# A change to a kernel

A Trainium2 kernel in Tile. Each change is traced through the code before it is run; then its result is given, and at the end why.

## The inputs

From the reference program:

~~~python
D_MODEL = 1024
BATCH = 1
SEQ = 2048
DEPTH = 1
HEAD_DIM = 64
N_HEADS_TOTAL = D_MODEL // HEAD_DIM
N_ATT_HEADS = N_HEADS_TOTAL // 2
N_RWKV_HEADS = N_HEADS_TOTAL - N_ATT_HEADS
ATT_WIDTH = N_ATT_HEADS * HEAD_DIM
RWKV_WIDTH = N_RWKV_HEADS * HEAD_DIM
MIX_WIDTH = ATT_WIDTH + RWKV_WIDTH
ROPE_DIM = HEAD_DIM // 4
ROPE_THETA = 500000.0
DILATED_PATTERNS = ((128, 1), (512, 4), (2048, 16))
SEQ_ALIGN = functools.reduce(math.lcm, [w for w, _ in DILATED_PATTERNS])
DECAY_LORA = 64
AAA_LORA = 64
GATE_LORA = 128
ATT_COLS = 3 * ATT_WIDTH
SHIFT_COLS = 3 * RWKV_WIDTH + DECAY_LORA + AAA_LORA + GATE_LORA
IN_COLS = ATT_COLS + SHIFT_COLS
FFN_HIDDEN = -(-8 * D_MODEL // (3 * 256)) * 256
ALPHA = (2.0 * DEPTH) ** 0.25
BETA = (8.0 * DEPTH) ** -0.25
LN_EPS = 1e-5
GN_EPS = 64e-5
L2_EPS = 1e-6
DECAY_SCALE = math.exp(-0.5)
kernel_name = 'hymba_dilated_attn_rwkv7_deepnorm'
~~~

The reference program's inputs, by name, type and shape:

~~~text
x: float32 [1, 2048, 1024]
positions: int32 [1, 2048]
w_in: float32 [1, 1024, 3328]
w_out: float32 [1, 1024, 1024]
mu_shift: float32 [1, 1792]
w0: float32 [1, 512]
w_decay_up: float32 [1, 64, 512]
a0: float32 [1, 512]
w_aaa_up: float32 [1, 64, 512]
w_gate_up: float32 [1, 128, 512]
k_k: float32 [1, 512]
k_a: float32 [1, 512]
r_k: float32 [1, 8, 64]
gn_g: float32 [1, 512]
gn_b: float32 [1, 512]
ln_mix_g: float32 [1, 1024]
ln_mix_b: float32 [1, 1024]
w_ffn_gate: float32 [1, 1024, 2816]
w_ffn_up: float32 [1, 1024, 2816]
w_ffn_down: float32 [1, 2816, 1024]
ln_ffn_g: float32 [1, 1024]
ln_ffn_b: float32 [1, 1024]
~~~

## The kernel

This version passes the check below. Parts that the changes do not touch are left out, as marked.

~~~python
import math
from contextlib import ExitStack
import numpy as np
import concourse.bass as bass
import concourse.tile as tile
from concourse import mybir
F32 = mybir.dt.float32
F32R = mybir.dt.float32r
I32 = mybir.dt.int32
U32 = mybir.dt.uint32
AF = mybir.ActivationFunctionType
ALU = mybir.AluOpType
AX = mybir.AxisListType
PSUM = bass.MemoryType.PSUM
DRAM = bass.MemoryType.DRAM
T = 2048
D = 1024
NQ = 4
UT = 256
NU = T // UT
NCU = UT // 128
QT = 512
KT = D // 128
AW = 512
# ... lines 25 to 28 left out
NH = FH // 128
WK, WB, WR, WN, IO = 2, 3, 4, 1, 4
FREE0, FREE1 = 14, 96
ALPHA = 2.0 ** 0.25
# ... lines 33 to 38 left out
_IN = [
    ("x", (1, T, D)), ("positions", (1, T)), ("w_in", (1, D, 3328)), ("w_out", (1, D, D)),
    ("mu_shift", (1, RWC)), ("w0", (1, 512)), ("w_decay_up", (1, 64, 512)), ("a0", (1, 512)),
    ("w_aaa_up", (1, 64, 512)), ("w_gate_up", (1, 128, 512)), ("k_k", (1, 512)), ("k_a", (1, 512)),
    ("r_k", (1, 8, 64)), ("gn_g", (1, 512)), ("gn_b", (1, 512)), ("ln_mix_g", (1, D)),
# ... lines 44 to 50 stand in the diff
    _CO[_n] = (_o, _o + _w)
    _o += _w
CWID = _o
def _constants():
    p = np.arange(128)
    c = np.zeros((128, CWID), np.float32)
    def put(name, a):
        lo, hi = _CO[name]
        c[:, lo:lo + a.shape[1]] = a
    put("ident", np.eye(128))
    s, t1 = p[:, None], np.arange(129)[None, :] - 1
    put("tri", ((s > 63) & (s <= t1)).astype(np.float32) - ((s > t1) & (s <= 63)).astype(np.float32))
    q, k = p[:, None], p[None, :]
# ... lines 64 to 76 stand in the diff
    arrays = {}
    for name, shape in _IN:
        a = np.asarray(inputs[name])
        assert a.shape == shape, name
        arrays[name] = a
    c, m = _constants()
    h = np.arange(8)[:, None] * 64
    part = [(h + np.arange(a, b)).ravel() for a, b in ((0, 8), (8, 16), (16, 32), (32, 48), (48, 64))]
    order = np.concatenate(part)
    arrays.update(x_t=arrays["x"][0].T, cst=c, msk=m.reshape(128, -1),
# ... lines 87 to 92 stand in the diff
    def __init__(self, tc, io):
        self.tc, self.nc, self.io = tc, tc.nc, io
        self.ctx = ExitStack()
        nc = self.nc
        dr = self.ctx.enter_context(tc.tile_pool(name="scratch", bufs=1, space=DRAM))
# ... lines 98 to 107 left out
        nc.sync.dma_start(self.c, io["cst"])
        self.ident = self.cst("ident")
    def cst(self, name):
        lo, hi = _CO[name]
        return self.c[:, lo:hi]
    def split(self, src, hi, lo, h_eng="act", l_eng="dve"):
        nc = self.nc
        if h_eng == "act":
            nc.scalar.copy(hi, src)
        elif h_eng == "pool":
            nc.gpsimd.tensor_copy(hi, src)
        else:
            nc.vector.tensor_copy(hi, src)
        e = nc.vector if l_eng == "dve" else nc.gpsimd
        e.tensor_tensor(lo, src, hi.bitcast(F32), op=ALU.subtract)
    def rope_tables(self):
        nc, tc = self.nc, self.tc
        with tc.tile_pool(name="rope", bufs=1) as p:
# ... lines 126 to 128 left out
            pos = self.io["positions"]
# ... lines 130 to 132 left out
            nc.vector.tensor_scalar(ang, ang, self.cst("invf"), None, op0=ALU.mult)
            parts, rest = [], TWO_PI
            for _ in range(3):
                e = math.floor(math.log2(rest)) - 6
                v = math.floor(rest / 2.0 ** e) * 2.0 ** e
                parts.append(v)
                rest -= v
            parts.append(rest)
# ... lines 141 to 164 left out
            def put(i, o):
                nc.sync.dma_start(self.cs_d[i].rearrange("f (g j) -> (f g) j", j=128), o)
# ... lines 167 to 173 left out
    def recurrent(self):
        nc, tc, io = self.nc, self.tc, self.io
        C = 128
        tri, e2 = self.cst("tri")[:, 0:129], self.cst("e2")
        with ExitStack() as es:
            def pool(name, bufs, **kw):
                return es.enter_context(tc.tile_pool(name=name, bufs=bufs, **kw))
# ... lines 181 to 188 left out
            rp = pool("rraw", 3)
            sm = pool("rsmall", 3)
            k1 = pool("rk1", 1)
# ... lines 192 to 194 left out
            cm = es.enter_context(tc.tile_pool(name="rcm", bufs=2, space=PSUM))
# ... lines 196 to 206 left out
            def rotate(y, Q, out):
                for a in range(4):
                    c0 = Q * QT + a * 128
# ... lines 210 to 230 left out
            def group(Q, kind, g):
                cols_ = slice(Q * QT, (Q + 1) * QT)
                w, c0 = {"r": (w_in, RW0 + g * 128), "v": (w_in, 2 * AW + g * 128),
# ... lines 234 to 236 left out
                for k0 in range(0, KT, WK):
                    wh = wp.tile([128, WK, 128], F32R, name="wrh", bufs=WB)
                    wl = wp.tile([128, WK, 128], F32R, name="wrl", bufs=WB)
                    raw = wp.tile([128, WK, 128], F32, name="wraw", bufs=WR)
                    nc.sync.dma_start(raw, w[128 * k0:128 * (k0 + WK), c0:c0 + 128].rearrange("(k p) c -> p k c", p=128))
                    self.split(raw, wh, wl, "act", "pool")
                    for i in range(WK):
# ... lines 244 to 247 left out
                        for a in range(WN):
                            p = slice(a * QT // WN, (a + 1) * QT // WN)
                            nc.tensor.matmul(y[:, p], wh[:, i], h[:, p], start=k == 0 and a == 0, stop=False)
                            nc.tensor.matmul(y[:, p], wh[:, i], l[:, p], start=False, stop=False)
                            nc.tensor.matmul(y[:, p], wl[:, i], h[:, p], start=False, stop=k == KT - 1 and a == WN - 1)
                if kind in "qk":
                    src = y
                    if g == 0:
                        yc = rp.tile([128, QT], F32, name="yc", bufs=1)
                        nc.scalar.copy(yc, y)
                        src = rp.tile([128, QT], F32, name="yq", tag="io", bufs=IO)
                        rotate(yc, Q, src)
                    h = rp.tile([128, QT], F32R, name="qh", tag="io", bufs=IO)
                    l = rp.tile([128, QT], F32R, name="ql", tag="io", bufs=IO)
                    if kind == "q":
                        nc.scalar.activation(h, src, AF.Copy, scale=-0.125)
                        nc.vector.scalar_tensor_tensor(l, src, -0.125, h.bitcast(F32), op0=ALU.mult, op1=ALU.subtract)
                        dsts = (self.q_d[:, 0:64], h), (self.q_d[:, 64:128], l)
                    else:
                        self.split(src, h, l)
# ... lines 268 to 274 left out
                else:
                    ys = rp.tile([128, QT], F32, name="ys", tag="io", bufs=IO)
                    nc.scalar.copy(ys, y)
                    if kind == "r":
                        nc.sync.dma_start(self.y_d[g * 128:(g + 1) * 128, 1 + Q * QT:1 + (Q + 1) * QT], ys)
                    else:
                        pool, tag = (mm, "mm") if at_[0] > FREE1 else (yp, "y")
                        t = pool.tile([128, 4, 128], F32, name="vt", tag=tag)
                        for a in range(4):
                            nc.tensor.transpose(t[:, a], ys[:, a * 128:(a + 1) * 128], self.ident)
                        vs = rp.tile([128, 4, 128], F32, name="vs", tag="io", bufs=IO)
                        nc.scalar.copy(vs, t)
                        nc.sync.dma_start(self.v_d[cols_, g * 128:g * 128 + 128].rearrange("(a p) c -> p a c", p=128), vs)
            def cols(name, n):
                t = k1.tile([128, n], F32, name="p_" + name)
# ... lines 290 to 296 stand in the diff
            TT_ = [(k2, k1)[i].tile([128, HC, 128], F32, name=f"TT{i}") for i in range(2)]
            GS = [k1.tile([128, 3, 128], F32, name=f"gs{i}") for i in range(8)]
            S = {hp: k1.tile([128, 128], F32, name=f"S{hp}") for hp in range(4)}
            tw = k1.tile([65, UT], F32, name="tw")
            prevfac = {}
            gsn = [0]
            def mixed(g, Q, out):
                raw = rp.tile([128, UT + 1], F32, name="raw")
                nc.sync.dma_start(raw, self.y_d[g * 128:(g + 1) * 128, Q * UT:(Q + 1) * UT + 1])
                nc.scalar.mul(out, raw[:, 1:], mu1[:, g:g + 1])
                nc.vector.scalar_tensor_tensor(out, raw[:, 0:UT], mu[:, g:g + 1], out, op0=ALU.mult, op1=ALU.add)
                return out
            def tmp(name, n=UT):
                return tp.tile([128, UT + NCU], F32, name=name, tag="t")[:, 0:n]
            def transposes(src):
                t = mm.tile([128, NCU, 128], F32, name="tr", tag="mm")
                for c in range(NCU):
                    nc.tensor.transpose(t[:, c], src[:, c * C:(c + 1) * C], self.ident)
                return t
            def prep(Q):
                u = dict(at=[], rt=[], bt=[], kt=[], fac=[])
                zl = mixed(12, Q, gp.tile([128, UT], F32, name="zl"))
                nc.scalar.activation(tw[0:64], zl[0:64], AF.Tanh)
                zg = mixed(13, Q, tmp("zg"))
                sg = gp.tile([128, UT], F32, name="sg", bufs=3)
                nc.scalar.activation(sg, zg, AF.Tanh, scale=0.5)
# ... lines 323 to 325 left out
                u["bs"] = bs = sm.tile([128, NCU, 8], F32, name="bs")
                th = []
                for c in range(NCU):
# ... lines 329 to 331 left out
                    nc.scalar.activation(t, pw, AF.Tanh, scale=0.5)
                    nc.gpsimd.tensor_scalar(t, t, 1.0, 1.0, op0=ALU.mult, op1=ALU.add)
                    th.append(t)
# ... lines 335 to 337 left out
            def pair(Q, hp, zl, th, u):
                pc = slice(hp * 128, hp * 128 + 128)
                one = slice(hp, hp + 1)
# ... lines 341 to 343 left out
                nc.scalar.copy(u["vn"][:, :, pc], transposes(zv))
                sq = tmp("sq")
                nc.scalar.activation(sq, zk, AF.Square, scale=kk_[:, one])
                pq = mm.tile([128, NCU, 2], F32, name="pq", tag="mm")
                for c in range(NCU):
                    nc.tensor.matmul(pq[:, c], sq[:, c * C:(c + 1) * C], e2, start=True, stop=True)
                nq = sm.tile([128, NCU, 2], F32, name="nq")
                nc.vector.tensor_scalar(nq, pq, L2_EPS * L2_EPS, None, op0=ALU.max)
                rn = sm.tile([128, NCU, 2], F32, name="rn")
                nc.gpsimd.tensor_tensor(rn, nq, mexp[:, 0:2 * NCU].rearrange("p (a b) -> p a b", a=NCU), op=ALU.pow)
# ... lines 354 to 361 stand in the diff
                Pi = tmp("Pi", 129 * NCU).rearrange("p (a b) -> p a b", a=NCU)
                pl = mm.tile([128, 2, 256], F32, name="pl", tag="mm")
                for c in range(NCU):
                    nc.tensor.matmul(pl[:, c, 0:129], th[c][:, pc], tri, start=True, stop=True)
                nc.scalar.activation(P, pl[:, :, 0:129], AF.Exp, scale=-0.5 * DSC)
                nc.scalar.activation(Pi, pl[:, :, 0:129], AF.Exp, scale=0.5 * DSC)
                pa = mm.tile([128, UT], F32, name="pa", tag="mm")
                nc.tensor.matmul(pa, wa[64:128, pc], zl[64:128], start=True, stop=True)
                ta = tmp("ta")
                nc.scalar.activation(ta, pa, AF.Tanh, bias=a0h[:, one], scale=0.5)
# ... lines 372 to 378 left out
                at = up.tile([128, UT], F32, name="at")
                nc.vector.tensor_tensor(v4(at), v4(kk), P[:, :, 0:128], op=ALU.mult)
                rt = up.tile([128, UT], F32, name="rt")
# ... lines 382 to 384 left out
                bt = up.tile([128, UT], F32, name="bt")
                nc.vector.scalar_tensor_tensor(v4(bt), v4(b1), -0.5, Pi[:, :, 1:129], op0=ALU.mult, op1=ALU.mult)
                kt = up.tile([128, UT], F32, name="kt")
# ... lines 388 to 391 left out
                for c in range(NCU):
                    nc.tensor.matmul(ps[:, c], rk[:, c * C:(c + 1) * C], e2, start=True, stop=True)
                nc.vector.tensor_copy(u["bs"][:, :, 2 * hp:2 * hp + 2], ps)
                fac = sm.tile([128, NCU], F32, name="fac", bufs=12)
                last = sm.tile([128, 1], F32, name="last", bufs=10)
# ... lines 397 to 403 left out
                for n, t in (("at", at), ("rt", rt), ("bt", bt), ("kt", kt), ("fac", fac)):
                    u[n].append(t)
            def invert_blocks(Q, u):
                TT = TT_[Q % 2]
                for hp in range(4):
                    for h in range(2):
                        rows = slice(64 * h, 64 * h + 64)
# ... lines 411 to 418 left out
                for b in range(4):
                    rows = slice(32 * b, 32 * b + 32)
# ... lines 421 to 438 left out
                for b in range(4):
                    rows = slice(32 * b, 32 * b + 32)
                    nc.sync.dma_start(TT[rows, :, rows], nd[1, :, b].rearrange("x c t -> c x t"))
                return nd
            def invert_merge(Q, nd):
                TT = TT_[Q % 2]
                for b in range(3):
                    rows = slice(32 * b, 32 * b + 32)
# ... lines 447 to 450 left out
                X = cm.tile([128, HC, 32], F32, name="X", tag="cm")
# ... lines 452 to 468 left out
                for q in range(HC // 8):
                    X = cm.tile([128, 8, 64], F32, name="X6", tag="cm")
# ... lines 471 to 479 left out
            def chunk_products(Q, c, hp, u):
# ... lines 481 to 488 left out
                for h in range(2):
                    rows = slice(64 * h, 64 * h + 64)
# ... lines 491 to 512 left out
                            nc.tensor.matmul(R[:, 2 * i:2 * i + 2].rearrange("p a b -> p (a b)"), u["at"][hp][:, cs], S[hp],
                                             start=True, stop=False)
# ... lines 515 to 660 left out
    def attention(self):
        nc, tc, io = self.nc, self.tc, self.io
        amask = self.cst("amask")
        with ExitStack() as es:
            def pool(name, bufs):
                return es.enter_context(tc.tile_pool(reuse_waits="tile", name=name, bufs=bufs))
            qk0 = pool("qk0", 2)
            sp = pool("sp2", 5)
            vp = pool("vp", 2)
            tp_ = pool("tp2", 6)
            mp = pool("mp", 2)
# ... lines 672 to 677 left out
            ps_c = es.enter_context(tc.tile_pool(reuse_waits="tile", name="ps_c", bufs=1, space=PSUM))
            def blocks(p):
                out = []
                for j in range(16):
                    if p == 0:
                        out.append((slice(128 * j, 128 * j + 128), slice(128 * max(j - 1, 0), 128 * j + 128), j > 0))
                    elif p == 1:
                        r, n = j // 4, j % 4
                        end = min(512 * (n + 1) + r, T)
                        out.append((slice(512 * n + r, end, 4), slice(512 * max(n - 1, 0) + r, end, 4), n > 0))
                    else:
                        out.append((slice(j, T, 16), slice(j, T, 16), False))
                return out
            def pair_loads(hp):
                Qs, Kh, Kl = [], [], []
                qk = (qk0, qk1)[hp % 2]
                for h in (2 * hp, 2 * hp + 1):
# ... lines 695 to 698 left out
                    for half in range(2):
                        rows = slice(half * 64, half * 64 + 64)
                        nc.sync.dma_start(a[rows].bitcast(F32), self.kh_d[h])
                        nc.sync.dma_start(b[rows].bitcast(F32), self.kl_d[h])
                    Qs.append(q)
                    Kh.append(a)
                    Kl.append(b)
                return Qs, Kh, Kl
            def load_v(hp, p):
                v = vp.tile([128, 16, 128], F32, name="v")
                cols = slice(hp * 128, hp * 128 + 128)
                if p == 0:
                    nc.sync.dma_start(v, self.v_d[:, cols].rearrange("(n j) c -> j n c", j=128))
                elif p == 1:
                    src = self.v_d[:, cols].rearrange("(n i r) c -> r i n c", i=128, r=4)
                    for r in range(4):
                        nc.sync.dma_start(v[:, 4 * r:4 * r + 4], src[r])
# ... lines 716 to 722 stand in the diff
                per = 4 if p == 2 else 2
                w = 128 if p == 2 else 256
                bl = blocks(p)
                probs = {}
                def scores(j0):
                    for h in range(2):
                        s = ps_s.tile([128, per, w], F32, name="s")
                        e = sp.tile([128, per, w], F32, name="e")
                        for i in range(per):
                            j = j0 + i
                            qsl, ksl, prev = bl[j]
                            c0 = 0 if (prev or p == 2) else 128
                            nc.tensor.matmul(s[:, i, c0:], Qs[h][:, qsl], Kh[h][:, ksl], start=True, stop=False)
# ... lines 736 to 744 stand in the diff
                    for h in range(2):
                        t = ps_t.tile([128, 4, 128], F32, name="t")
                        used = []
                        for b in range(per):
                            kb = b0 + b
                            todo = [(kb, 128 if p != 2 else 0, 2 * b if p != 2 else b)]
                            if p != 2 and kb + 1 < 16 and bl[kb + 1][2]:
                                todo.append((kb + 1, 0, 2 * b + 1))
                            for j, c, slot in todo:
                                e, i = probs[h, j]
                                nc.tensor.transpose(t[:, slot], e[:, i, c:c + 128], self.ident)
                                used.append(slot)
                        n = max(used) + 1
                        ts = tp_.tile([128, 4, 128], F32, name="ts")
                        if h == 0:
                            nc.scalar.copy(ts[:, :n], t[:, :n])
                        else:
                            nc.vector.tensor_copy(ts[:, :n], t[:, :n])
                        out.append(ts)
                    return out
                def gather(J, pT):
                    acc = ps_o.tile([128, 4, 128], F32, name="acc")
                    q0 = 4 * J
                    def mm(kb, slot, n, qs, start, stop):
                        for h in range(2):
                            rows = slice(64 * h, 64 * h + 64)
                            nc.tensor.matmul(acc[rows, qs:qs + n], v[:, kb, rows], pT[kb // per][h][:, slot:slot + n],
# ... lines 772 to 802 left out
                else:
                    scores(0)
                    for i in range(8):
                        if i < 7:
                            scores(2 * i + 2)
                        pT[i] = transposed(2 * i)
# ... lines 809 to 841 stand in the diff
                nc.vector.reciprocal(ls, ls)
                nc.vector.tensor_tensor(w, w, ls[:, None, :].to_broadcast([128, 3, 32]), op=ALU.mult)
                if True:
                    ft = ps_c.tile([96, 128], F32, name="ft", tag="cv")
                    nc.tensor.transpose(ft, w.rearrange("p a b -> p (a b)"), self.ident)
                    fs = mp.tile([96, 128], F32, name="fs")
# ... lines 848 to 850 left out
                for Q in range(NQ):
                    cols = slice(Q * QT, (Q + 1) * QT)
                    us = []
                    for p in range(3):
                        u = fp.tile([128, QT], F32, name="u", bufs=3)
                        if hp < 3 or Q >= NPE:
                            f = fp.tile([128, QT], F32, name="f", bufs=6)
                            src = self.f_d[hp, p]
                            for h in range(2):
                                s = src[h:h + 1, cols]
                                nc.sync.dma_start(f[64 * h:64 * h + 64], bass.AP(tensor=s.tensor, offset=s.offset,
                                                                                 ap=[[0, 64], [1, QT]]))
                            (nc.vector if p == 2 else nc.gpsimd).tensor_tensor(u, os_[p][:, cols], f, op=ALU.mult)
                        else:
                            g = ps_s.tile([128, 4, 128], F32, name="g", tag="s")
                            for n in range(4):
                                for h in range(2):
                                    nc.tensor.matmul(g[64 * h:64 * h + 64, n], w4[:, p, h, 4 * Q + n:4 * Q + n + 1].to_broadcast([128, 64]),
                                                     self.ident, start=True, stop=True)
                            g = g.rearrange("p a b -> p (a b)")
                            if p == 0:
                                f = fp.tile([128, QT], F32, name="f", bufs=6)
                                nc.scalar.copy(f, g)
                                nc.gpsimd.tensor_tensor(u, os_[p][:, cols], f, op=ALU.mult)
                            else:
                                nc.vector.tensor_tensor(u, os_[p][:, cols], g, op=ALU.mult)
                        us.append(u)
                    if hp < 3 or Q >= NPE:
                        nc.gpsimd.tensor_tensor(us[0], us[0], us[1], op=ALU.add)
                        nc.vector.tensor_tensor(us[0], us[0], us[2], op=ALU.add)
                    else:
                        nc.vector.tensor_tensor(us[1], us[1], us[2], op=ALU.add)
                        nc.vector.tensor_tensor(us[0], us[0], us[1], op=ALU.add)
# ... lines 884 to 895 stand in the diff
        self.nc.sync.dma_start(t, bass.AP(tensor=a.tensor, offset=a.offset, ap=[[0, 128], [1, D]]))
        return t
    def norm(self, sp, t, g, b, eps, mexp, fast=False):
        nc = self.nc
        st = sp.tile([128, 2, 6], F32, name="st", bufs=4)
        for i in range(2):
            nc.vector.bn_stats(st[:, i], t[:, i * 512:(i + 1) * 512])
        mv = sp.tile([128, 2], F32, name="mv", bufs=4)
        nc.vector.bn_aggr(mv, st)
        rs = sp.tile([128, 1], F32, name="rs", bufs=4)
        nc.gpsimd.tensor_tensor(rs, mv[:, 1:2], eps, op=ALU.add)
        nc.gpsimd.tensor_tensor(rs, rs, mexp, op=ALU.pow)
        if fast:
            nc.vector.scalar_tensor_tensor(t, t, mv[:, 0:1], g, op0=ALU.subtract, op1=ALU.mult)
            nc.vector.scalar_tensor_tensor(t, t, rs, b, op0=ALU.mult, op1=ALU.add)
        else:
            nc.vector.tensor_scalar(t, t, mv[:, 0:1], rs, op0=ALU.subtract, op1=ALU.mult)
            nc.gpsimd.tensor_tensor(t, t, g, op=ALU.mult)
            nc.gpsimd.tensor_tensor(t, t, b, op=ALU.add)
    def tail(self):
        nc, tc, io = self.nc, self.tc, self.io
        with ExitStack() as es:
            def pool(name, bufs, **kw):
                return es.enter_context(tc.tile_pool(name=name, bufs=bufs, reuse_waits="tile", **kw))
            hp_ = pool("thid", 16)
            rp = pool("traw", 3)
            wp = pool("tw", 5)
            np_ = pool("tn", 8)
            c1 = pool("tc1", 1)
            sp = pool("tsm", 1)
            ip = pool("tin", 1)
            ps = pool("tps", 4, space=PSUM)
            pg = pool("tpg", 4, space=PSUM)
            rows = {}
            eps = c1.tile([128, 1], F32, name="eps")
# ... lines 931 to 938 stand in the diff
                           for i, q in enumerate(banks)}
# ... lines 940 to 950 stand in the diff
                                tk = slice(tt % 4 * 128, tt % 4 * 128 + 128)
                                y = acc[tt, half]
                                nc.tensor.matmul(y, h[:, tk], wh, start=k == ks[0], stop=False)
                                nc.tensor.matmul(y, l[:, tk], wh, start=False, stop=False)
                                nc.tensor.matmul(y, h[:, tk], wl, start=False, stop=k == ks[-1])
                        next(beside, None)
                    for tt in tts:
                        for half in halves:
                            cs = slice(half * 512, half * 512 + 512)
                            if alpha:
                                nc.vector.scalar_tensor_tensor(z[tt][:, cs], z[tt][:, cs], alpha, acc[tt, half],
# ... lines 962 to 968 stand in the diff
            def residual(B):
                z = []
                for tt in range(4):
                    t = np_.tile([128, D], F32, name="z")
                    nc.sync.dma_start(t, io["x"][0, (4 * B + tt) * 128:(4 * B + tt + 1) * 128])
                    z.append(t)
                return z
            def mix(Bs, zs, ks, alpha, keep=False, beside=iter(()), groups=None, done=None):
                kept = {}
                def lhs(k):
                    if k in kept:
# ... lines 980 to 986 stand in the diff
                        else:
                            pair = [wp.tile([128, QT], F32R, name=f"om{i}", tag=("wh", "wl")[i]) for i in range(2)]
                        self.split(raw, *pair)
                        pairs.append(pair)
# ... lines 991 to 993 left out
                product(io["w_out"][0], ks, lhs, [t for z in zs for t in z], alpha, groups, beside, done)
            def norm_mix(z, fast=False):
                for t in z:
                    self.norm(sp, t, rows["ln_mix_g"], rows["ln_mix_b"], eps, mexp, fast)
                    yield
            names = ("B11", "B21", "T2", "T3", "T1", "T4", "B22")
            def operands(z, hT):
                for n in names:
                    hT[n] = [ip.tile([128, 4, 256], F32R, name=n + i) for i in "hl"]
                for k in range(4):
                    src = {}
                    for i in range(2):
                        tp = pg.tile([128, 512], F32, name="tp", tag="y")
# ... lines 1007 to 1013 stand in the diff
                    t = sp.tile([128, 4, 256], F32, name="T", tag="g", bufs=2)
                    for i, (n, p, q) in enumerate((("T1", "B12", "B11"), ("T2", "B22", "T1"), ("T3", "B22", "B12"), ("T4", "T2", "B21"))):
                        nc.gpsimd.tensor_tensor(t[:, i], src[p], src[q], op=ALU.subtract)
                        src[n] = t[:, i]
                    yield
                    for n in names:
                        self.split(src[n], hT[n][0][:, k], hT[n][1][:, k])
                    yield
            def up(hT, js, beside=iter(())):
                hid = [None] * NH
                for j in js[::2]:
                    g = sp.tile([128, 2, 512], F32, name="g", bufs=2)
                    for n in ("w_ffn_gate", "w_ffn_up"):
                        raws = []
                        for i in range(2):
                            raw = rp.tile([128, 4, 256], F32, name="graw")
                            nc.sync.dma_start(raw, io[n][0][i * 512:i * 512 + 512, j * 128:j * 128 + 256]
                                              .rearrange("(k p) c -> p k c", p=128))
                            raws.append(raw)
                        A = {f"A{r + 1}{c + 1}": raws[c][:, :, r * 128:r * 128 + 128] for r in range(2) for c in range(2)}
                        def comb(name, p, q, op, dst=None):
                            if dst is None:
                                dst = sp.tile([128, 4, 128], F32, name=name)
# ... lines 1037 to 1039 left out
                        comb("S2", "S1", "A11", ALU.subtract)
                        comb("S3", "A11", "A21", ALU.subtract, A["A21"])
                        comb("S4", "A12", "S2", ALU.subtract)
                        def mul(a, b):
                            wh = wp.tile([128, 4, 128], F32R, name="gh", tag="wh")
                            wl = wp.tile([128, 4, 128], F32R, name="gl", tag="wl")
                            self.split(A[a], wh, wl, "act", "dve")
                            y = pg.tile([128, 256], F32, name="y")
                            for k in range(4):
                                h, l = (t[:, k] for t in hT[b])
                                nc.tensor.matmul(y, wh[:, k], h, start=k == 0, stop=False)
                                nc.tensor.matmul(y, wh[:, k], l, start=False, stop=False)
                                nc.tensor.matmul(y, wl[:, k], h, start=False, stop=k == 3)
                            return y
                        c = g if n == "w_ffn_gate" else sp.tile([128, 2, 512], F32, name="c")
                        lo, hi = slice(0, 256), slice(256, 512)
                        p1 = sp.tile([128, 256], F32, name="p1")
                        nc.scalar.copy(p1, mul("A11", "B11"))
                        nc.vector.tensor_tensor(c[:, 0, lo], p1, mul("A12", "B21"), op=ALU.add)
                        u2 = sp.tile([128, 256], F32, name="u2")
                        nc.vector.tensor_tensor(u2, p1, mul("S2", "T2"), op=ALU.add)
                        u3 = sp.tile([128, 256], F32, name="u3")
# ... lines 1062 to 1065 left out
                        nc.vector.tensor_tensor(c[:, 1, lo], u3, mul("A22", "T4"), op=ALU.subtract)
# ... lines 1067 to 1071 left out
                    for i in range(2):
                        h = hp_.tile([128, QT], F32R, name="h", tag="hid")
                        l = hp_.tile([128, QT], F32R, name="l", tag="hid")
                        self.split(g[:, i], h, l, "act", "pool")
                        hid[j + i] = (h, l)
                    next(beside, None)
                return hid
            both = [[np_.tile([128, D], F32, name="z") for _ in range(4)] for _ in range(2)]
            mix((0, 1), both, [4, 5, 6, 7], 0.0, True)
            for n in ("ln_mix_g", "ln_mix_b", "ln_ffn_g", "ln_ffn_b"):
                rows[n] = self.row(c1, n)
            z, zn = both
            hT = {}
            for B, zs in enumerate(both):
# ... lines 1086 to 1092 stand in the diff
                    mix((0,), (z,), [0, 1, 2, 3], 1.0, True, groups=SPLIT, done=norm_mix(z, True))
                else:
                    mix((1,), (zn,), [0, 1, 2, 3], 1.0, True, operands(z, hT))
            parts = [list(range(a, b)) for a, b in ((0, 8), (8, 16), (16, NH))]
            def finish(z, B, fast=False):
                for tt, t in enumerate(z):
                    self.norm(sp, t, rows["ln_ffn_g"], rows["ln_ffn_b"], eps, mexp, fast)
                    nc.sync.dma_start(io["out"][0, (4 * B + tt) * 128:(4 * B + tt + 1) * 128], t)
                    yield
            tasks = norm_mix(zn, FAST)
            for B in range(NQ):
                for p, js in enumerate(parts):
                    hid = up(hT, js, tasks)
                    groups = done = None
                    if p == 1 and 0 < B < NQ - 1:
                        zn = residual(B + 1)
                        mix((B + 1,), (zn,), list(range(KT)), ALPHA)
                        tasks = norm_mix(zn, FAST)
                    elif p == 2 and B < NQ - 1:
# ... lines 1112 to 1119 stand in the diff
def body(tc, io):
    layer = Layer(tc, io)
    layer.rope_tables()
    layer.recurrent()
# ... lines 1124 to 1126 left out
def kernel(**inputs):
# ... lines 1128 to 1130 left out
    arrays, io = _arrays(inputs), {}
    for name, a in arrays.items():
        io[name] = nc.dram_tensor(name, a.shape, mybir.dt.from_np(a.dtype), kind="ExternalInput").ap()
    io["out"] = nc.dram_tensor("out", (1, T, D), F32, kind="ExternalOutput").ap()
    with tile.TileContext(nc, schedule_with_timeline_sim=True) as tc:
        body(tc, io)
    r = run_bass_kernel_spmd(nc, [arrays], core_ids=[0])
    return r.results[0]["out"]
~~~

## The check

Each version is built for the chip and then run in the instruction-level simulator with its race detector on. The run must end, and the outputs must be finite and agree with the reference within bounds. A version can fail by a data race, a semaphore race, a deadlock, NaN or inf, wrong values, a read of memory that it has not written, or a refusal by the build. The simulator fills memory that was never written with NaN and refuses most reads of bytes that still belong to an earlier tile. Tile gives a tile its slot at its first write; tiles of one tag take their slots in the order in which the code first writes them, while other ready work may be reordered; a deadlock over slots is found when the kernel is built.

## Change 1, to the kernel above

~~~diff
--- before.py
+++ after.py
@@ -44,7 +44,7 @@
     ("ln_mix_b", (1, D)), ("w_ffn_gate", (1, D, FH)), ("w_ffn_up", (1, D, FH)),
     ("w_ffn_down", (1, FH, D)), ("ln_ffn_g", (1, D)), ("ln_ffn_b", (1, D)),
 ]
-_CW = {"ident": 128, "tri": 130, "amask": 256, "d8": 8, "e16": 16, "d32": 32, "nl": 4, "e2": 2, "invf": 1, "sel": 128}
+_CW = {"ident": 128, "tri": 130, "amask": 256, "d8": 8, "e16": 16, "e4": 128, "m4": 16, "nl": 4, "e2": 2, "invf": 1, "sel": 128}
 _CO = {}
 _o = 0
 for _n, _w in _CW.items():
@@ -64,13 +64,14 @@
     put("amask", np.concatenate([np.where(k >= q, 0.0, BIG), np.where(k <= q, 0.0, BIG)], 1))
     put("d8", (p[:, None] % 8 == np.arange(8)))
     put("e16", (p[:, None] // 8 == np.arange(16)))
-    put("d32", (p[:, None] % 32 == np.arange(32)))
+    put("e4", (p[:, None] % 32 == k // 4))
     put("nl", (p[:, None] // 32 == np.arange(4)))
+    put("m4", (p[:, None] % 4 == np.arange(16) // 4))
     put("e2", (p[:, None] // 64 == np.arange(2)))
     half = 8
     invf = (500000.0 ** (-np.arange(half) / half)).astype(np.float32)
     put("invf", np.repeat(invf, 16)[:, None])
-    put("sel", (k // 64 == p[:, None]))
+    put("sel", (k // 64 == p[:, None] % 32) & (p[:, None] < 34))
     m = np.concatenate([(k > q), (k >= q), (k >= q)], 1).astype(np.uint32)
     return c, m
 def _arrays(inputs):
@@ -87,6 +88,7 @@
                   w_qk=arrays["w_in"][0][:, np.concatenate([order, AW + order])])
     return {n: np.ascontiguousarray(a) for n, a in arrays.items()}
 FAST = True
+LASTLOW = ("pool", "pool", "dve")
 NPE = 1
 SPLIT = [((0, 1), (0, 1)), ((2, 3), (0, 1))]
 class Layer:
@@ -290,7 +292,11 @@
                 nc.sync.dma_start(t, io[name].rearrange("o (g p) -> p (o g)", p=128) if name != "r_k"
                                   else io[name].rearrange("o (g a) c -> (a c) (o g)", a=2))
                 return t
-            sel = self.cst("sel")[0:2]
+            sel = k1.tile([34, 128], F32R, name="selr")
+            nc.vector.tensor_copy(sel, self.cst("sel")[0:34])
+            RR = [k1.tile([34, UT], F32R, name=f"RR{i}") for i in range(2)]
+            for t in RR:
+                nc.vector.tensor_scalar(t, self.c[0:34, 0:UT], 0.0, None, op0=ALU.mult)
             HC = 8 * NCU
             GA = k2.tile([128, HC, 128], F32, name="GA")
             TN = k2.tile([128, HC, 64], F32, name="TN")
@@ -354,8 +360,8 @@
                 pr = mm.tile([2, NCU, 128], F32, name="pr", tag="mm")
                 for c in range(NCU):
                     nc.tensor.transpose(pr[:, c], rn[:, c], self.ident)
-                rr = sm.tile([2, UT], F32, name="rr", bufs=2)
-                nc.scalar.copy(rr, pr.rearrange("p a b -> p (a b)"))
+                rr = RR[hp % 2]
+                self.split(pr.rearrange("p a b -> p (a b)"), rr[0:2], rr[32:34])
                 pb = mm.tile([128, UT], F32, name="pb", tag="mm")
                 nc.tensor.matmul(pb, sel, rr, start=True, stop=True)
                 P = tmp("P", 129 * NCU).rearrange("p (a b) -> p a b", a=NCU)
@@ -716,7 +722,7 @@
                 else:
                     nc.sync.dma_start(v, self.v_d[:, cols].rearrange("(i r) c -> i r c", r=16))
                 return v
-            def pattern(hp, p, ql, m, l):
+            def pattern(hp, p, ql, ml):
                 Qs, Kh, Kl = ql
                 v = load_v(hp, p)
                 o = op.tile([128, T], F32, name="o")
@@ -736,9 +742,9 @@
                             nc.tensor.matmul(s[:, i, c0:], Qs[h][:, qsl], Kl[h][:, ksl], start=False, stop=True)
                             mk = amask[:, 128:] if not prev else amask
                             nc.vector.tensor_tensor_reduce(e[:, i, c0:], s[:, i, c0:], mk, 1.0, BIG, ALU.add, ALU.min,
-                                                           m[:, p, h, j:j + 1])
-                            nc.scalar.activation(e[:, i, c0:], e[:, i, c0:], AF.Exp, bias=m[:, p, h, j:j + 1], scale=-1.0,
-                                                 accum_out=l[:, p, h, j:j + 1])
+                                                           ml[:, p, 0, h, j:j + 1])
+                            nc.scalar.activation(e[:, i, c0:], e[:, i, c0:], AF.Exp, bias=ml[:, p, 0, h, j:j + 1], scale=-1.0,
+                                                 accum_out=ml[:, p, 1, h, j:j + 1])
                             probs[h, j] = (e, i)
                 def transposed(b0):
                     out = []
@@ -809,33 +815,38 @@
                         if i % 2:
                             gather(i // 2, pT)
                 return o
-            def merge(hp, os_, m, l):
-                d8 = self.cst("d8")[:, :, None].to_broadcast([128, 8, 16])
-                d32 = self.cst("d32")[:, None, :, None].to_broadcast([128, 4, 32, 4])
-                cv = ps_c.tile([128, 2, 2, 2, 16], F32, name="cv")
-                for a, src in enumerate((m, l)):
-                    for h in range(2):
-                        w2 = mp.tile([128, 4, 32, 4], F32, name="w2", bufs=1)
-                        i2 = src[:, 1, h].rearrange("p (r n) -> p n r", r=4)[:, :, None, :].to_broadcast([128, 4, 32, 4])
-                        nc.vector.tensor_tensor(w2, i2, d32, op=ALU.mult)
-                        for n in range(4):
-                            nc.tensor.matmul(cv[:, a, 0, h, 4 * n:4 * n + 4], w2[:, n].rearrange("p a b -> p (a b)"),
-                                             self.cst("nl"), start=True, stop=True)
-                        w3 = mp.tile([128, 8, 16], F32, name="w3")
-                        nc.vector.tensor_tensor(w3, src[:, 2, h][:, None, :].to_broadcast([128, 8, 16]), d8, op=ALU.mult)
-                        nc.tensor.matmul(cv[:, a, 1, h], w3.rearrange("p a b -> p (a b)"), self.cst("e16"), start=True, stop=True)
-                ml = mp.tile([128, 2, 3, 32], F32, name="ml")
-                nc.vector.tensor_copy(ml[:, 0, 0], m[:, 0].rearrange("p h n -> p (h n)"))
-                nc.vector.tensor_copy(ml[:, 1, 0], l[:, 0].rearrange("p h n -> p (h n)"))
-                nc.vector.tensor_copy(ml[:, :, 1:3], cv.rearrange("p a b h n -> p a b (h n)"))
+            def merge(hp, os_, stats):
+                a4 = stats.rearrange("p a b h n -> p a (b h) n")
+                cv = ps_c.tile([128, 320], F32, name="cv")
+                w1 = mp.tile([128, 4, 64], F32, name="w1", bufs=1)
+                nc.vector.tensor_tensor(w1, a4[:, 1].rearrange("p a n -> p (a n)")[:, None, :].to_broadcast([128, 4, 64]),
+                                        self.cst("nl")[:, :, None].to_broadcast([128, 4, 64]), op=ALU.mult)
+                nc.tensor.matmul(cv[:, 0:256], self.cst("e4"), w1.rearrange("p q a -> p (q a)"), start=True, stop=True)
+                w3 = mp.tile([128, 4, 8, 16], F32, name="w3", bufs=1)
+                nc.vector.tensor_tensor(w3, a4[:, 2, :, None].to_broadcast([128, 4, 8, 16]),
+                                        self.cst("d8")[:, None, :, None].to_broadcast([128, 4, 8, 16]), op=ALU.mult)
+                for i in range(4):
+                    nc.tensor.matmul(cv[:, 256 + 16 * i:272 + 16 * i], w3[:, i].rearrange("p a b -> p (a b)"), self.cst("e16"),
+                                     start=True, stop=True)
+                w2 = mp.tile([128, 16, 16], F32, name="w2", bufs=1)
+                nc.vector.tensor_tensor(w2, cv[:, 0:256].rearrange("p (g n) -> p g n", g=16),
+                                        self.cst("m4")[:, None, :].to_broadcast([128, 16, 16]), op=ALU.mult)
+                wr = mp.tile([128, 4, 4, 4], F32, name="wr")
+                nc.vector.tensor_reduce(wr.rearrange("p q a n -> p (q a) n"), w2.rearrange("p g (r n) -> p g n r", r=4),
+                                        axis=AX.X, op=ALU.add)
+                ml = mp.tile([128, 3, 4, 16], F32, name="mln")
+                nc.vector.tensor_copy(ml[:, 0], a4[:, 0])
+                nc.vector.tensor_copy(ml[:, 1].rearrange("p a (n q) -> p a n q", q=4), wr.rearrange("p q a n -> p a n q"))
+                nc.vector.tensor_copy(ml[:, 2].rearrange("p a n -> p (a n)"), cv[:, 256:320])
+                ml = ml.rearrange("p a (b h) n -> p a b (h n)", b=2)
                 mx = mp.tile([128, 32], F32, name="mx")
-                nc.vector.tensor_tensor(mx, ml[:, 0, 0], ml[:, 0, 1], op=ALU.min)
-                nc.vector.tensor_tensor(mx, mx, ml[:, 0, 2], op=ALU.min)
+                nc.vector.tensor_tensor(mx, ml[:, 0, 0], ml[:, 1, 0], op=ALU.min)
+                nc.vector.tensor_tensor(mx, mx, ml[:, 2, 0], op=ALU.min)
                 w = mp.tile([128, 3, 32], F32, name="w")
-                nc.vector.tensor_tensor(w, mx[:, None, :].to_broadcast([128, 3, 32]), ml[:, 0], op=ALU.subtract)
+                nc.vector.tensor_tensor(w, mx[:, None, :].to_broadcast([128, 3, 32]), ml[:, :, 0], op=ALU.subtract)
                 nc.scalar.activation(w, w, AF.Exp)
                 wl = mp.tile([128, 3, 32], F32, name="wl")
-                nc.vector.tensor_tensor(wl, w, ml[:, 1], op=ALU.mult)
+                nc.vector.tensor_tensor(wl, w, ml[:, :, 1], op=ALU.mult)
                 ls = mp.tile([128, 32], F32, name="ls")
                 nc.vector.tensor_tensor(ls, wl[:, 0], wl[:, 1], op=ALU.add)
                 nc.vector.tensor_tensor(ls, ls, wl[:, 2], op=ALU.add)
@@ -884,12 +895,11 @@
                     nc.sync.dma_start(self.o_d[hp, :, cols], us[0])
             for hp in range(4):
                 ql = pair_loads(hp)
-                m = mp.tile([128, 3, 2, 16], F32, name="m")
-                l = mp.tile([128, 3, 2, 16], F32, name="l")
+                ml = mp.tile([128, 3, 2, 2, 16], F32, name="ml")
                 os_ = []
                 for p in range(3):
-                    os_.append(pattern(hp, p, ql, m, l))
-                merge(hp, os_, m, l)
+                    os_.append(pattern(hp, p, ql, ml))
+                merge(hp, os_, ml)
     def row(self, pool, n):
         t = pool.tile([128, D], F32, name="b_" + n)
         a = self.io[n]
@@ -931,8 +941,8 @@
             nc.vector.memset(eps, LN_EPS)
             mexp = c1.tile([128, 1], F32, name="mexp")
             nc.vector.memset(mexp, -0.5)
-            def product(w, ks, lhs, z, alpha, groups=None, beside=iter(()), done=None):
-                n = len(z)
+            def product(w, ks, lhs, z, alpha, groups=None, beside=iter(()), done=None, lows=("dve",)):
+                n, n_split = len(z), 0
                 for tts, halves in groups or [(range(n), (0,)), (range(n), (1,))]:
                     banks = [(tt, half) for half in halves for tt in tts]
                     acc = {q: ps.tile([128, 512], F32, name="acc") if i < 4 else pg.tile([128, 512], F32, name="acc2", tag="y")
@@ -940,11 +950,12 @@
                     for k in ks:
                         pairs = None
                         for half in halves:
-                            raw = rp.tile([128, 512], F32, name="draw")
+                            raw = rp.tile([128, 512], F32, name="draw", bufs=4)
                             nc.sync.dma_start(raw, w[k * 128:(k + 1) * 128, half * 512:half * 512 + 512])
                             wh = wp.tile([128, 512], F32R, name="wh")
                             wl = wp.tile([128, 512], F32R, name="wl")
-                            self.split(raw, wh, wl, "act", "dve")
+                            n_split += 1
+                            self.split(raw, wh, wl, "act", lows[n_split % len(lows)])
                             pairs = pairs or lhs(k)
                             for tt in tts:
                                 h, l = pairs[tt // 4]
@@ -962,7 +973,7 @@
                                                                op0=ALU.mult, op1=ALU.add)
                             else:
                                 nc.scalar.copy(z[tt][:, cs], acc[tt, half])
-                        if done:
+                        if done and halves[-1]:
                             next(done)
                 for _ in beside:
                     pass
@@ -980,7 +991,7 @@
                         return kept[k]
                     pairs = []
                     for B in Bs:
-                        raw = rp.tile([128, QT], F32, name="or", bufs=2)
+                        raw = rp.tile([128, QT], F32, name="or", tag="draw", bufs=4)
                         nc.sync.dma_start(raw, self.o_d[k, :, B * QT:(B + 1) * QT])
                         if keep:
                             pair = [hp_.tile([128, QT], F32R, name="oh", tag="hid") for i in range(2)]
@@ -1007,7 +1018,7 @@
                         for tt in range(4):
                             c0 = (k + 4 * i) * 128
                             nc.tensor.transpose(tp[:, tt * 128:(tt + 1) * 128], z[tt][:, c0:c0 + 128], self.ident)
-                        t = sp.tile([128, 512], F32, name=f"hr{i}")
+                        t = sp.tile([128, 512], F32, name="hr", bufs=3)
                         nc.scalar.copy(t, tp)
                         src[f"B{i + 1}1"], src[f"B{i + 1}2"] = t[:, 0:256], t[:, 256:512]
                     yield
@@ -1086,7 +1097,7 @@
                 for tt, t in enumerate(zs):
                     for half in range(2):
                         cs = slice(half * 512, half * 512 + 512)
-                        xr = sp.tile([128, 512], F32, name="xr", tag=f"hr{half}")
+                        xr = sp.tile([128, 512], F32, name="xr", tag="c")
                         nc.sync.dma_start(xr, io["x"][0, (4 * B + tt) * 128:(4 * B + tt + 1) * 128, cs])
                         nc.vector.scalar_tensor_tensor(t[:, cs], xr, ALPHA, t[:, cs], op0=ALU.mult, op1=ALU.add)
                 if B == 0:
@@ -1112,8 +1123,9 @@
                         hT = {}
                         tasks = operands(zn, hT)
                     elif p == 2:
-                        groups, done = [((0, 1, 2), (0, 1)), ((3,), (0, 1))], finish(z, B, True)
-                    product(io["w_ffn_down"][0], js, lambda k: hid[k:k + 1], z, 1.0 if p else ALPHA, groups, tasks, done)
+                        groups, done = [((0, 1, 2), (0, 1)), ((3,), (0,)), ((3,), (1,))], finish(z, B, True)
+                    product(io["w_ffn_down"][0], js, lambda k: hid[k:k + 1], z, 1.0 if p else ALPHA, groups, tasks, done,
+                            LASTLOW if done else ("dve",))
                 if B < NQ - 1:
                     tasks = finish(z, B, FAST)
                     z = zn
~~~

### Trace

1. Hunks in order.
- Constants: `d32` (32 columns) goes; `e4` (128) and `m4` (16) come; `sel` gains rows 32 and 33. `LASTLOW` is added.
- `recurrent`: `sel` becomes an F32R tile [34,128] in `k1`; two F32R tiles `RR` [34,256] are zeroed; `rr` becomes `RR[hp % 2]`, written by `split` from PSUM tile `pr`.
- `pattern`: `m` and `l` merge into `ml` [128,3,2,2,16].
- `merge`: `cv` [128,320] in `ps_c`; new `w1`, `w3`, `w2`, `wr`, `mln`.
- `product`: `lows`; tag `draw` at 4 slots; `done` gated by `halves[-1]`.
- `or` joins `draw`; `hr0` and `hr1` become `hr` with 3 slots; `xr` joins tag `c`.
- Last down-projection: three groups and `LASTLOW`.

2. `sel` and `RR`. Row 0 and row 32 select `k // 64 == 0`; rows 1 and 33 select `k // 64 == 1`; rows 2 to 31 are 0, since `k // 64` is at most 1. Is all of `RR` written before `matmul(pb, sel, rr)`? `tensor_scalar(t, self.c[0:34, 0:UT], 0.0, ...)` writes rows 0 to 33. Its source columns 0 to 255 are `ident` and the first 128 columns of `tri`, all finite, so the product is 0. The printed read of the `sel` constant is the copy of `[0:34]`. The matmul then gives high plus low per head half.

3. `split(pr, rr[0:2], rr[32:34])`. ScalarE copies PSUM partitions 0 and 1 to `rr[0:2]`. VectorE computes `lo = src - hi`: `src` is in PSUM at partition 0, `hi` in SBUF at partition 0, the output starts at 32. One PSUM tensor input is the limit in the Trainium skill, "PSUM — Partial Sum Buffer", and one is used. The warning of the Trainium skill, "VectorE: DVE Perf Modes", concerns two SBUF inputs starting in different quadrants; only one input is in SBUF. The subtraction reads `hi`, so it follows the ScalarE read of the same bank. `RR[0]` serves hp 0 and 2 as one tile, so the hp 2 write waits on the hp 0 matmul's read. Both matmul operands start at partition 0 with 34 rows, both F32R, both written by engine instructions with F32R outputs. Whether the builder accepts a 34-row F32R matmul, the Trainium skill does not say; this remains a risk, not a finding.

4. `pattern`. `ml[:, p, 0, h, j]` takes the minimum and `ml[:, p, 1, h, j]` the sum, for each p, h and j, as `m` and `l` did. `a4` index `(b h)` = 2b + h, called a.

5. Pattern 1 regrouping. Block j = 4r + n, partition i holds token 512n + r + 4i. The target is partition t of block N = 4n + q, token 512n + 128q + t, so r = t % 4 and i = 32q + t // 4. `w1[i, q, x]` = stats[i, x] where `i // 32 == q`, with x = 16a + j. `e4[i, t]` is 1 where `i % 32 == t // 4`. So `cv[t, 64q + x]` = stats[32q + t // 4, x]. Viewed as `(g n)` with g = 16: 64q + 16a + j gives g = 4q + a. `m4[t, j]` keeps `j // 4 == t % 4`, and the reduce over r of `(r n)` leaves `wr[t, q, a, n]`. The copy puts it at `ml[t, 1, a, 4n + q]`. Test: t = 5, q = 2, n = 1 needs token 773 = 512 + 1 + 4·65; i = 64 + 1 = 65, r = 1, block 9. These agree. Last case: t = 127, q = 3, n = 3 gives i = 127, r = 3, token 2047.

6. Pattern 2. Token j + 16i = 128N + t gives j = t % 16, i = 8N + t // 16. `w3[i, a, u, j]` keeps `i % 8 == u`; column 16u + j = t; `e16` keeps `i // 8 == N`. The output lands at `cv[t, 256 + 16a + N]`, columns 256 to 319, matching `ml[:, 2]` as `(a n)`.

7. `cv` is 320·4 = 1280 bytes, within one 2048-byte bank. Five matmuls each carry `start=True, stop=True` on disjoint columns. A start clears written-bits and leaves data, and none accumulates, so columns 0 to 255 survive. Could a sum with zeros spread a non-finite value? Each row has its own key unmasked, so the minimum and sum are finite. `ft` shares tag `cv` with one slot; it is written after `w`, which derives from the last `cv` read, so no cycle forms. After the rearrange, `ml[:, p, 0]` is the minimum and `ml[:, p, 1]` the sum, in `(h n)` order as before. `mln` has its own tag, apart from `ml`.

8. `done` gating. `SPLIT` groups have halves (0,1): `halves[-1]` = 1, four `next` calls for four yields. Last projection: group one gives tt 0, 1, 2; `((3,),(0,))` skips; `((3,),(1,))` gives tt 3, after both halves of `z[3]` are updated. That is four calls for four yields. `acc` tiles number 6, 1, 1.

9. `LASTLOW`. With "pool", GpSimd subtracts `wh` from `raw`, both SBUF, output F32R `wl`; no PSUM operand, so rule 3 of the PSUM page is met. It reads `wh` from ScalarE, a cross-engine dependency on the tile.

10. Tag `draw`, 4 slots, both sites with `bufs=4` and [128,512]. Worst trip, `mix((0,1), ...)`: one weight `raw` and two `or`, each released by its `split`. Can a split wait on a slot held through a later `draw`? With `keep=False` the order is raw, `wh`, `wl`, or, `om0`, `om1`, matmuls: two of five slots per tag. With `keep=True`, 4 k × 2 blocks × 2 = 16 `hid` tiles, unchanged. Each split waits only on work earlier in code, such as its load and earlier matmuls.

11. Tag `hr`, 3 slots: trip k holds two tiles, read by the four subtractions and the splits of the same trip. Trip k+1 takes the third slot, and its second tile waits on trip k's first, whose readers are earlier in code.

12. Tag `c`, one slot in `sp`. `xr` is written by DMA and read at once by the next line; 16 such tiles pass in turn. All come before the first `up`, where `c` is first written, and the last `xr` reader needs only `mix` results. The slot stays 4096 bytes.

13. Space. Constants grow by 112·4 = 448 bytes per partition. `recurrent` adds 512 + 2·1024 and drops two `rr` slots of 1024. In `tail`, `hr` goes from 2 to 3 slots (+2048); `draw` 3 plus `or` 2 becomes 4 (−2048). In `attention`, `w1` 1024, `w3` 2048, `w2` 1024 replace 2048 + 2·512. Other pools are left out, so no total can be formed.

14. No race, cycle, unwritten read or index fault was found. The riskiest new access is the matmul reading all 34 rows of `RR`, closed by the zeroing `tensor_scalar` and the `split`. A refusal by the build over that matmul or over space is possible but not shown. The forecast is a pass.

Verdict before the run: it passes the check (chance of passing: 73 in 100).

### Result

The version passed the check.

## Why change 1 passed

A near version failed with a data race:

~~~text
PsumBankConflict: PSUM bank conflict (core 0): PE WRITE(cv_15044) and the earlier PE WRITE(cv_15044) both use PSUM bank 7, partitions 0-31, and nothing orders them: the earlier instruction is PE instruction #5785 and engine PE is only synchronized with PE instructions through #5772. PSUM collision: two Tensor Engine matmuls from different row tiles (stationary operands at SBUF partitions 0 and 32, tiling mode 32x128) write the same PSUM bank quadrant (partitions 0-127 and 0-127) without ordering. The PE array runs different row tiles of one tiling mode concurrently; on trn2 this is NRT error 1004 (PSUM_COLLISION) at 4 or more fp32 columns per matmul and silently wrong sums at 1-2 columns.
[cut]
~~~

From that version to this one (the hunks that bear on the fault; 10 others are left out):

~~~diff
--- before.py
+++ after.py
@@ -45,5 +45,5 @@
     ("w_ffn_down", (1, FH, D)), ("ln_ffn_g", (1, D)), ("ln_ffn_b", (1, D)),
 ]
-_CW = {"ident": 128, "tri": 130, "amask": 256, "d8": 8, "e16": 16, "e4": 128, "m4": 16, "e2": 2, "invf": 1, "sel": 128}
+_CW = {"ident": 128, "tri": 130, "amask": 256, "d8": 8, "e16": 16, "e4": 128, "m4": 16, "nl": 4, "e2": 2, "invf": 1, "sel": 128}
 _CO = {}
 _o = 0
@@ -66,4 +66,5 @@
     put("e16", (p[:, None] // 8 == np.arange(16)))
     put("e4", (p[:, None] % 32 == k // 4))
+    put("nl", (p[:, None] // 32 == np.arange(4)))
     put("m4", (p[:, None] % 4 == np.arange(16) // 4))
     put("e2", (p[:, None] // 64 == np.arange(2)))
@@ -813,9 +819,8 @@
                 a4 = stats.rearrange("p a b h n -> p a (b h) n")
                 cv = ps_c.tile([128, 320], F32, name="cv")
-                c1 = cv[:, 0:256].rearrange("p (q a n) -> p q a n", q=4, a=4)
-                for q in range(4):
-                    rows = slice(32 * q, 32 * q + 32)
-                    nc.tensor.matmul(c1[:, q].rearrange("p a n -> p (a n)"), self.cst("e4")[rows],
-                                     a4[rows, 1].rearrange("p a n -> p (a n)"), start=True, stop=True, tile_position=(32 * q, 0))
+                w1 = mp.tile([128, 4, 64], F32, name="w1", bufs=1)
+                nc.vector.tensor_tensor(w1, a4[:, 1].rearrange("p a n -> p (a n)")[:, None, :].to_broadcast([128, 4, 64]),
+                                        self.cst("nl")[:, :, None].to_broadcast([128, 4, 64]), op=ALU.mult)
+                nc.tensor.matmul(cv[:, 0:256], self.cst("e4"), w1.rearrange("p q a -> p (q a)"), start=True, stop=True)
                 w3 = mp.tile([128, 4, 8, 16], F32, name="w3", bufs=1)
                 nc.vector.tensor_tensor(w3, a4[:, 2, :, None].to_broadcast([128, 4, 8, 16]),
~~~

The place most open to a fault is the pattern 1 regrouping into `cv`, 320·4 = 1280 bytes in one PSUM bank. The near version filled columns 0 to 255 with four matmuls of 32 rows each, 64 columns wide, `self.cst("e4")[rows]` at `tile_position=(32 * q, 0)`. The message names two writes of `cv_15044` with stationary operands at partitions 0 and 32, likely q = 0 and q = 1, unordered in bank 7.

The rule stands in the message and in the Trainium skill, "PSUM — Partial Sum Buffer": matmuls from different row tiles of one tiling mode run concurrently and may not write one PSUM bank quadrant at once; disjoint columns do not protect them. The page gives the same outcome, error 1004 at 4 or more fp32 columns, so 64 columns would likely raise it on a chip (not run).

This version moves the choice of q into the data: `w1` is the statistics times `nl`, zero unless `i // 32 == q`. Then `nc.tensor.matmul(cv[:, 0:256], self.cst("e4"), w1...)` contracts all 128 rows at once. The four `w3` matmuls also take 128-row stationary operands from partition 0, as the `w2[:, n]` matmuls of the earlier passing kernel did. All five writers share one row tile, so TensorE's program order separates them.

The trace in hindsight. The forecast was right. Steps 5 and 6 decided the values: token 773 and token 2047 recount correctly. One detail of step 5 is false: in the token 773 test, r = 1 and n = 1 give source block 4·1 + 1 = 5, not 9; the mapping it tests still holds. Step 7 cleared the five `cv` matmuls on bank size, disjoint columns and written-bits, and never asked whether they share a row tile; the near version met those three conditions and failed. The closing fact, full 128-row operands from partition 0, went unstated, and step 14 named the `RR` matmul as riskiest instead. The pass settles step 3's doubt on the 34-row F32R matmul and step 13's on space, which rested on left-out pools, for the build and simulator only.

To carry over. When a change adds or regroups matmuls that write one PSUM tile, check the start partition and row count of each stationary operand: writes from different row tiles into one bank quadrant that nothing orders can collide even on disjoint columns.
